# A change to a kernel

A Trainium2 kernel in Tile. Each change is traced through the code before it is run; then its result is given, and at the end why.

## The inputs

From the reference program:

~~~python
D_MODEL = 1024
BATCH = 1
SEQ = 1024
DEPTH = 1
N_META = 16
HEAD_DIM = 64
N_Q_HEADS = 8
N_KV_HEADS = 2
GQA_GROUP = N_Q_HEADS // N_KV_HEADS
ATTN_WIDTH = N_Q_HEADS * HEAD_DIM
KV_WIDTH = N_KV_HEADS * HEAD_DIM
WINDOW = 128
BLOCK = 128
CONV_WIDTH = D_MODEL // 2
CONV_TAPS = 31
N_BRANCHES = 2
REL_BUCKETS = 32
REL_MAX_DIST = 128
D_FF = 2816
FFN_TAPS = 3
LN_EPS = 1e-5
DEEPNORM_ALPHA = (2.0 * DEPTH) ** 0.25
DEEPNORM_BETA = (8.0 * DEPTH) ** -0.25
IN_COLS = ATTN_WIDTH + 2 * KV_WIDTH + 2 * CONV_WIDTH + N_BRANCHES * D_MODEL
kernel_name = "hybrid_conformer_swa_sink_gated"
_drawn_inputs = setup_inputs
def setup_inputs(seed: int = 0) -> dict:
    key = jax.random.key(seed)
    ks = jax.random.split(key, 24)
    def nrm(k, shape, s):
        return jax.random.normal(k, shape, jnp.float32) * s
    col_scale = jnp.ones((IN_COLS,), jnp.float32).at[
        ATTN_WIDTH + KV_WIDTH:ATTN_WIDTH + 2 * KV_WIDTH].set(DEEPNORM_BETA)
    return {
        "x": nrm(ks[0], (BATCH, SEQ, D_MODEL), 1.0),
        "meta_tokens": nrm(ks[1], (N_META, D_MODEL), 1.0),
        "in_ln_g": 1.0 + nrm(ks[2], (D_MODEL,), 0.02),
        "in_ln_b": nrm(ks[3], (D_MODEL,), 0.02),
        "rel_bias": nrm(ks[4], (REL_BUCKETS, N_Q_HEADS), 0.1),
        "w_in": nrm(ks[5], (DEPTH, D_MODEL, IN_COLS), D_MODEL ** -0.5) * col_scale,
        "b_in": nrm(ks[6], (DEPTH, IN_COLS), 0.01),
        "attn_sinks": nrm(ks[7], (DEPTH, N_Q_HEADS), 0.5),
        "w_attn_proj": nrm(ks[8], (DEPTH, ATTN_WIDTH, D_MODEL), ATTN_WIDTH ** -0.5 * DEEPNORM_BETA),
        "conv_dw": nrm(ks[9], (DEPTH, CONV_TAPS, CONV_WIDTH), CONV_TAPS ** -0.5),
        "conv_dw_b": nrm(ks[10], (DEPTH, CONV_WIDTH), 0.01),
        "conv_ln_g": 1.0 + nrm(ks[11], (DEPTH, CONV_WIDTH), 0.02),
        "conv_ln_b": nrm(ks[12], (DEPTH, CONV_WIDTH), 0.02),
        "w_conv_proj": nrm(ks[13], (DEPTH, CONV_WIDTH, D_MODEL), CONV_WIDTH ** -0.5 * DEEPNORM_BETA),
        "w_out": nrm(ks[14], (DEPTH, D_MODEL, D_MODEL), D_MODEL ** -0.5 * DEEPNORM_BETA),
        "ln1_g": 1.0 + nrm(ks[15], (DEPTH, D_MODEL), 0.02),
        "ln1_b": nrm(ks[16], (DEPTH, D_MODEL), 0.02),
        "ffn_w_up": nrm(ks[17], (DEPTH, D_MODEL, 2 * D_FF), D_MODEL ** -0.5 * DEEPNORM_BETA),
        "ffn_dw": nrm(ks[18], (DEPTH, FFN_TAPS, 2 * D_FF), FFN_TAPS ** -0.5),
        "ffn_dw_b": nrm(ks[19], (DEPTH, 2 * D_FF), 0.01),
        "ffn_w_down": nrm(ks[20], (DEPTH, D_FF, D_MODEL), D_FF ** -0.5 * DEEPNORM_BETA),
        "ln2_g": 1.0 + nrm(ks[21], (DEPTH, D_MODEL), 0.02),
        "ln2_b": nrm(ks[22], (DEPTH, D_MODEL), 0.02),
    }
def setup_inputs(seed=0):
    import zlib
    import numpy as np
    out = dict(_drawn_inputs(seed))
    spreads = {}
    factors = {'meta_tokens': 4.318,
     'in_ln_g': 2.769,
     'in_ln_b': 2.976,
     'rel_bias': 8.0,
     'b_in': 8.0,
     'attn_sinks': 64.0,
     'w_attn_proj': 3.868,
     'conv_dw_b': 25.983,
     'conv_ln_g': 62.82,
     'conv_ln_b': 64.0,
     'ln1_g': 7.747,
     'ln1_b': 7.767,
     'ffn_dw_b': 27.079,
     'ln2_g': 20.568,
     'ln2_b': 21.279}
    for name, (base, spread) in spreads.items():
        noise = np.random.default_rng([zlib.crc32(name.encode()), seed]).standard_normal(out[name].shape)
        drawn = base * np.exp(spread * noise) if base else spread * noise
        out[name] = __import__('jax').numpy.asarray(drawn.astype(out[name].dtype))
    for name, factor in factors.items():
        out[name] = (out[name] * factor).astype(out[name].dtype)
    return out
~~~

## The kernel

This version passes the check below. Parts that the changes do not touch are left out, as marked.

~~~python
from contextlib import ExitStack, contextmanager
import numpy as np
import concourse.bass as bass
import concourse.tile as tile
from concourse import mybir
from concourse._compat import with_exitstack
import concourse._compat as _compat
def _quiet(msg, *args, **kwargs):
    pass
_compat.warn_once_per_call_stack = _quiet
_compat.log.warn_once_per_call_stack = _quiet
try:
# ... lines 13 to 15 left out
F = mybir.dt.float32
R = mybir.dt.float32r
# ... lines 18 to 20 left out
P = 128
D = 1024
KC = D // P
NMETA = 16
S = 1024
# ... lines 26 to 28 left out
HD = 64
NH = 8
NKV = 2
# ... lines 32 to 37 left out
NB = S // P
# ... lines 39 to 58 left out
J_BAND, J_META, J_META0, J_METAQ, J_LEN = 0, 384, 400, 544, 564
def bias_table():
# ... lines 61 to 64 left out
    e = np.zeros((33, J_LEN), np.float32)
    for j in range(J_LEN):
# ... lines 67 to 79 left out
_W = (58 + 2 * KC, NH, 176, P, TAPS * CH)
COLS = [(sum(_W[:i]), sum(_W[:i + 1])) for i in range(len(_W))]
N_COLS = sum(_W)
@with_exitstack
def tile_hybrid_layer(
    ctx: ExitStack, tc: tile.TileContext,
    x, meta_tokens, cols_in, table_in, ln0_in, w_z, w_ab, w_out, ln1_in, w_up, w_down, ln2_in, out,
):
    nc = tc.nc
    PSUM = bass.MemoryType.PSUM
    def dram(ap, offset, dims):
        return bass.AP(tensor=ap.tensor, offset=ap.offset + offset, ap=[list(d) for d in dims])
    def load(o, i):
        return nc.sync.dma_start(out=o, in_=i)
    def store(o, i):
        return nc.scalar.dma_start(out=o, in_=i)
    def f32(ap):
        return ap.bitcast(F)
    def after(ins, first):
        tc.add_manual_dep(ins.ins, first.ins.name, mybir.DependencyInfo(
            mybir.DependencyClass.NoSync, mybir.DependencyReason.SCHED_ONLY), reason="order of work")
    @contextmanager
    def rank(p):
        saved = tc.cur_priority
        tc.cur_priority = p
        yield
        tc.cur_priority = saved
    const = ctx.enter_context(tc.tile_pool(name="const", bufs=1, side="left"))
    wraw_p = ctx.enter_context(tc.tile_pool(name="wraw", bufs=2, side="left"))
    wsp_p = ctx.enter_context(tc.tile_pool(name="wsp", bufs=2, side="left"))
    small = ctx.enter_context(tc.tile_pool(name="small", bufs=4, side="left"))
    const2 = ctx.enter_context(tc.tile_pool(name="const2", bufs=1, side="left"))
    constr = ctx.enter_context(tc.tile_pool(name="constr", bufs=1, side="right"))
    arena = ctx.enter_context(tc.tile_pool(name="arena", bufs=1, side="left"))
    dpool = ctx.enter_context(tc.tile_pool(name="scratch", bufs=1, space=bass.MemoryType.DRAM))
    FA = arena.tile([P, 6144], F, name="FA")
    RHC = arena.tile([P, KC * T], R, name="RHC")
    RHO = arena.tile([P, KC * T], R, name="RHO")
    OB = arena.tile([P, 4 * U], F, name="OB")
    v1d = dpool.tile([NH, J_LEN], F, name="v1d")
    vd = dpool.tile([P, NH, J_LEN], F, name="vd")
    kd = dpool.tile([P, T], F, name="kd")
    qd = dpool.tile([P, 2 * 4 * U], F, name="qd")
    rd = dpool.tile([NH, S], F, name="rd")
    sgd = dpool.tile([2, KC, P, U], F, name="sgd")
    h0d = dpool.tile([U, D], F, name="h0d")
    h1d = dpool.tile([S, D], F, name="h1d")
    fd = dpool.tile([FC, P, S], F, name="fd")
    td, sd = (dpool.tile([FH, P, 4 * 512], F, name=n) for n in ("td", "sd"))
    ps_stack = ExitStack()
    pat = ps_stack.enter_context(tc.tile_pool(name="pat", bufs=1, space=PSUM, reuse_waits="tile"))
    qsp_stack = ExitStack()
    qsp = qsp_stack.enter_context(tc.tile_pool(name="qsp", bufs=2, side="right", reuse_waits="tile"))
    start = ExitStack()
    sp = start.enter_context(tc.tile_pool(name="start", bufs=1, side="right", reuse_waits="tile"))
    eps = const2.tile([P, 1], F, name="eps")
    nsink = const2.tile([P, 2 * NH], F, name="nsink")[:, :NH]
    with rank(0):
        nc.vector.memset(eps, EPS)
        nc.scalar.activation(nsink[:, 0:1], eps, AF.Abs_reciprocal_sqrt)
    xm = sp.tile([P, D], F, name="xm")
    with rank(0):
        nc.gpsimd.memset(xm[32:64], 0.0)
        nc.gpsimd.memset(xm[64:96], 0.0)
    with rank(-1):
        for i in range(2):
            store(xm[i * NMETA:(i + 1) * NMETA], meta_tokens)
    xt = []
    def load_x(j):
        t = sp.tile([P, D], F, name=f"x{j}", tag="x", bufs=8)
        load(t, x[0, j * P:(j + 1) * P, :])
        xt.append(t)
    for j in range(NB):
        with rank((10, 11, 15, 17, 18, 20, 21, 22)[j]):
            load_x(j)
    tc.cur_priority = RK_START
    n_right, n_kept = COLS[2][0], COLS[-1][0]
    colr = constr.tile([P, n_right], F, name="colr")
    coll = const.tile([P, n_kept - n_right + 24], F, name="coll")[:, :n_kept - n_right]
    with rank(12):
        load(coll, cols_in[:, n_right:n_kept])
        load(colr, cols_in[:, :n_right])
    colA, sink = (colr[:, a:b] for a, b in COLS[:2])
# ... lines 163 to 171 stand in the diff
    b0col = lambda k: colA[:, 38 + k:39 + k]
    cdwb = lambda c: colA[:, 46 + c:47 + c]
    clng = lambda c: colA[:, 50 + c:51 + c]
    clnb = lambda c: colA[:, 54 + c:55 + c]
    g1col = lambda k: colA[:, 58 + k:59 + k]
    b1col = lambda k: colA[:, 66 + k:67 + k]
    ffw = lambda t, c: cff[:, t * 44 + c:t * 44 + c + 1]
    def ones_of(pool, behind=None, dtype=R):
        t = pool.tile([P, P], dtype, name="ones", tag="ones", bufs=1)
        if dtype is F:
            ins = nc.vector.memset(t, 1.0 / CW)
        else:
            ins = nc.vector.tensor_scalar(t, ident, 0.0, 1.0 / CW, OP.mult, OP.add)
        if behind is not None:
            after(ins, behind)
        return t
    ones = ones_of(sp, dtype=F)
    qb = const2.tile([P, 4], F, name="qb")
    half_ = constr.tile([P, 1], F, name="half")
    nc.vector.memset(half_, 0.5)
    def ln_stats(srcs, pool=None, tag="", bufs=4, behind=None, half_stats=None):
        pool = pool or small
        J = len(srcs)
        n = max(n for _, n in srcs)
        mv = pool.tile([P, J, 2], F, name="mv", tag="mv" + tag, bufs=bufs)
        if any(m < n for _, m in srcs):
            nc.vector.memset(mv, 1.0)
        for j, (src, m) in enumerate(srcs):
            st = half_stats or small.tile([P, 2, 6], F, name="st")
            for i in range(0 if half_stats is None else 2, 2):
                ins = nc.vector.bn_stats(st[:m, i, :], src[:, i * 512:(i + 1) * 512])
                if behind is not None:
                    after(ins, behind)
                    behind = None
            nc.vector.bn_aggr(mv[:m, j], st[:m].rearrange("p a b -> p (a b)"))
        sd = pool.tile([P, 2, J], F, name="sd", tag="sd" + tag, bufs=bufs)
        t_, r_ = (sd[:n, i] for i in range(2))
        var = mv[:n, :, 1]
        nc.scalar.activation(r_, var, AF.Abs_reciprocal_sqrt, bias=eps[:n], scale=1.0)
        nc.vector.scalar_tensor_tensor(t_, var, EPS, r_, OP.add, OP.mult)
        nc.vector.scalar_tensor_tensor(t_, t_, -0.5, r_, OP.mult, OP.mult)
        nc.vector.scalar_tensor_tensor(r_, t_, 1.5, r_, OP.add, OP.mult)
        return [(mv[:m, j, 0:1], r_[:m, j:j + 1]) for j, (_, m) in enumerate(srcs)]
    def h0(k, hl, a, b):
        o = k * ZA if a < ZA else KC * ZA + k * ZN - ZA
        return (RHO, RHC)[hl][:, o + a:o + b]
    gb = sp.tile([P, 2, D], F, name="gb")
    load(gb[:, :, :].rearrange("p a b -> p (a b)"), dram(ln0_in, 0, [[0, P], [1, 2 * D]]))
    gb_scaled = []
    def residual(src, mu, rs, n, first, dst):
        if not gb_scaled:
            gb_scaled.append(1)
            after(nc.vector.tensor_scalar(gb, gb, ALPHA, None, OP.mult), last_split[3])
        src = src[:n]
        nc.vector.scalar_tensor_tensor(src, src, mu[:n], gb[:n, 0], OP.subtract, OP.mult)
        nc.vector.scalar_tensor_tensor(src, src, rs[:n], gb[:n, 1], OP.mult, OP.add)
        load(dst, src[first:n])
    tc.cur_priority = RK_QKV
    def wraw(shape):
        return wraw_p.tile(shape, F, name="wr", tag="wr")
    def split(raw, hi, lo, behind=None):
        ins = nc.scalar.copy(hi, raw)
        if behind is not None:
            after(ins, behind)
        return nc.vector.tensor_tensor(lo, raw, f32(hi), OP.subtract)
    def chunks(t):
        return [t[:, o:o + D].rearrange("p (k c) -> p k c", k=KC) for o in W_AT]
    def wsp(dtype=R):
        return wsp_p.tile([P, W_LEN], dtype, name="w", tag="w")
    def wsp_flat(dtype=R):
        t = wsp(dtype)
        return [t[:, o:o + D] for o in W_FLAT]
    fills, cin_done, gate_mm, gate_last = [0], [], {}, []
    last_fill, last_split, z_last = [], [], []
    def weights(shape, fill):
        fills[0] += 1
        n = fills[0]
        own = n == 3
        raw = OB[:, 0:D].rearrange("p (k c) -> p k c", k=KC) if own else wraw(shape)
        with rank({1: 13, 2: 16, 3: 19, 4: 23}.get(n, RK_SPLIT)):
            last_fill.append(fill(raw))
        hi, lo = chunks(sp.tile([P, W_LEN], R, name="w3") if own else wsp())
        if n <= 3:
            return hi, lo, raw
        with rank(RK_SPLIT):
            last_split.append(split(raw, hi, lo))
            if n == 7:
                after(last_split[-1], cin_done[-1])
        return hi, lo
    def product(ps, terms, behind=None):
        n = len(terms)
        for i, (ah, al, bh, bl) in enumerate(terms):
            ins = nc.tensor.matmul(ps, al, bh, start=i == 0, stop=False)
            if i == 0 and behind is not None:
                after(ins, behind)
# ... lines 267 to 269 left out
    def z_group(wt, g, a, b, evac):
        hi, lo = wt
        ps = pat.tile([P, 512], F, name="ps_z", tag="mm", bufs=3)
        last = product(ps[:, :b - a], [(hi[:, k], lo[:, k], h0(k, 0, a, b), h0(k, 1, a, b)) for k in range(KC)],
                       z_last[-1] if z_last else None)
        z_last.append(last)
        with rank(RK_EVAC):
# ... lines 277 to 281 left out
    def in_cols(m):
        return lambda raw: load(raw, w_z[m])
# ... lines 284 to 290 left out
    def k_evac(g, a, b, ps):
        t = stage(b - a)
        nc.scalar.activation(t, ps, AF.Identity, bias=bcol(4), scale=1.0)
        store(kd[:, a:b], t)
# ... lines 295 to 299 left out
    def q_evac(r):
        def evac(g, a, b, ps):
# ... lines 302 to 306 left out
            for hl, (put, x) in enumerate(((store, f32(h)), (load, f32(l)))):
# ... lines 308 to 318 left out
    def in_order():
        done = []
        def put(ins):
            if done:
                after(ins, done[-1])
            done.append(ins)
            return ins
        return put, done
    (dv, dv_done), (ac, ac_done), (pe, pe_done) = (in_order() for _ in range(3))
    V = nc.vector
# ... lines 329 to 332 left out
    def stat(t, *js):
        J = len(tokens[t])
        if t not in norms:
            norms[t] = [sp.tile([P, J, 2], F, name=f"mv{t}")] + [sp.tile([P, J], F, name=f"{n}{t}") for n in "trm"]
        for j in js:
            x_, n = src_of(j)
            st_ = small.tile([P, 2, 6], F, name="st")
            for i in range(2):
                dv(V.bn_stats(st_[:n, i], x_[:, i * 512:(i + 1) * 512]))
            dv(V.bn_aggr(norms[t][0][:n, tokens[t].index(j)], st_[:n].rearrange("p a b -> p (a b)")))
    def scales():
        dv(V.tensor_scalar(qb, colA[:, 0:4], HD ** -0.5, None, OP.mult))
        dv(V.tensor_scalar(colA[:, 10:30], colA[:, 10:30], 0.5, None, OP.mult))
        dv(V.tensor_scalar(nsink, sink, -1.0, None, OP.mult))
    half_st = {}
    c15 = sp.tile([P, 1], F, name="c15")
    nc.vector.memset(c15, 1.5)
    def half_stat(t, j, i):
        if t not in norms:
            norms[t] = [sp.tile([P, len(tokens[t]), 2], F, name=f"mv{t}")] + [
                sp.tile([P, len(tokens[t])], F, name=f"{n}{t}") for n in "trm"]
        if i == 0:
            half_st[j] = small.tile([P, 2, 6], F, name="st")
        dv(V.bn_stats(half_st[j][:, i], xt[j][:, i * 512:(i + 1) * 512]))
        if i == 1:
            dv(V.bn_aggr(norms[t][0][:, tokens[t].index(j)], half_st[j][:, :].rearrange("p a b -> p (a b)")))
# ... lines 359 to 362 left out
    def newton(t):
        n = src_of(tokens[t][0])[1]
        mv, t_, r_, m_ = (x_[:n] for x_ in norms[t])
        stt = V.scalar_tensor_tensor
        dv(stt(t_, mv[:, :, 1], EPS, r_, OP.add, OP.mult))
        dv(stt(t_, t_, -0.5, r_, OP.mult, OP.mult))
        dv(stt(r_, t_, 1.5, r_, OP.add, OP.mult))
        dv(stt(m_, mv[:, :, 0], -1.0, r_, OP.mult, OP.mult))
# ... lines 371 to 382 left out
    def norm(t, j, on_dve, halves=(0, 512)):
        x_, n = src_of(j)
        i = tokens[t].index(j)
        mv, t_, r_, m_ = norms[t]
        if halves[0] == 0:
            xns[j] = sp.tile([P, D], F, name="xn", tag="xn", bufs=4) if j >= 0 else xm
        to = xns[j] if j >= 0 else xm[96:]
        for a in halves:
            if on_dve:
                dv(V.tensor_scalar(to[:, a:a + 512], x_[:, a:a + 512], r_[:n, i:i + 1], m_[:n, i:i + 1], OP.mult, OP.add))
            else:
                ac(nc.scalar.activation(to[:, a:a + 512], x_[:, a:a + 512], AF.Identity, bias=m_[:n, i:i + 1],
                                        scale=r_[:n, i:i + 1]))
        if halves[-1]:
            later.append((x_, mv[:n, i, 0:1], r_[:n, i:i + 1], n, j))
    GT = [(-1, 0, 1), (2, 3, 4), (5, 6, 7)]
    turned, tms = {}, {}
    def turns(g, *ks):
        n = len(GT[g])
        c = HG[g][1] - HG[g][0]
        at = {}
        for k in ks:
            at[k] = pat.tile([P, 512], F, name="ps_h0", tag="st"[k % 2], bufs=2)
            turned[g, k] = at[k][:, n * P - c:n * P]
        for tiles in (GT[g][:2], GT[g][2:]):
            for k in ks:
                for j in tiles:
                    i = GT[g].index(j)
                    pe(nc.tensor.transpose(at[k][:, i * P:(i + 1) * P], xns[j][:, k * P:(k + 1) * P], ident))
    def scaled(g, *ks):
        a, b = HG[g]
        for k in ks:
            tm = FA[:, 1044 + 272 * k:][:, :272] if g == 0 else sp.tile([P, 384], F, name="tm", tag="tm", bufs=5)
            ac(nc.scalar.activation(tm, turned[g, k], AF.Identity, bias=b0col(k), scale=g0col(k)))
            tms[g, k] = tm
    def high(g, *ks, on_dve=False):
        a, b = HG[g]
        for k in ks:
            if on_dve:
                dv(V.tensor_copy(h0(k, 0, a, b), tms[g, k]))
            else:
                ac(nc.scalar.copy(h0(k, 0, a, b), tms[g, k]))
    def low(g, *ks):
        a, b = HG[g]
        for k in ks:
            dv(V.tensor_tensor(h0(k, 1, a, b), tms[g, k], f32(h0(k, 0, a, b)), OP.subtract))
    def parts(g, *ks):
        for k in ks:
            high(g, k, on_dve=True)
            low(g, k)
    first = [weights([P, KC, P], in_cols(m)) for m in (4, 5, 0)]
    evacs0 = [k_evac, v_evac, q_evac(0)]
    def whigh(i):
        ac(nc.scalar.copy(first[i][0], first[i][2]))
    def wlow(i):
        hi, lo, raw = first[i]
        last_split.append(dv(V.tensor_tensor(lo, raw, f32(hi), OP.subtract)))
    sums0 = {}
    def span(i, g):
        a, b = HG[g]
        return (U0 if i == 2 and g == 0 else a), b
    def z_first(g, tiles, *ks, raw=False):
        for i in tiles:
            a, b = span(i, g)
            if ks[0] == 0:
                sums0[i] = pat.tile([P, 512], F, name="ps_z", tag="mm", bufs=3)[:, :b - a]
        for k in ks:
            for i in tiles:
                a, b = span(i, g)
                hi, lo, w = first[i]
                if raw:
                    pe(nc.tensor.matmul(sums0[i], w[:, k], tms[g, k][:, a - HG[g][0]:], start=k == 0, stop=k == KC - 1))
                    continue
                for j, (w, hl) in enumerate(((lo, 0), (hi, 0), (hi, 1))):
                    ins = nc.tensor.matmul(sums0[i], w[:, k], h0(k, hl, a, b), start=k + j == 0,
                                           stop=k == KC - 1 and j == 2)
                    if j == 0:
                        pe(ins)
                    pe_done.append(ins)
    def evac(g, *tiles):
        for i in tiles:
            a, b = span(i, g)
            with rank(RK_EVAC):
# ... lines 466 to 473 stand in the diff
    norm(0, -1, False, (0,))
    stat(1, 0)
    stat(1, 1)
    table(1)
    norm(0, -1, False, (512,))
    newton(1)
    norm(1, 0, True)
    norm(1, 1, False)
    scales()
    turns(0, 0, 1, 2, 3)
    stat(2, 2)
    scaled(0, 0)
    z_first(0, (0,), 0, raw=True)
    for k in range(4):
        scaled(0, k + 1)
        turns(0, k + 4)
        z_first(0, (0,), k + 1, raw=True)
    parts(0, 0)
    scaled(0, 5, 6, 7)
    z_first(0, (0,), 5, 6, 7, raw=True)
    evac(0, 0)
    stat(2, 3)
    stat(2, 4)
    table(2)
    whigh(1)
    z_first(0, (1,), *range(8), raw=True)
    evac(0, 1)
    newton(2)
    norm(2, 2, True)
    norm(2, 4, True)
    whigh(2)
    norm(2, 3, False)
    wlow(2)
    high(0, *range(1, 8))
    low(0, *range(1, 8))
    turns(1, 0, 1, 2, 3)
    scaled(1, 0, 1, 2, 3)
    z_first(0, (2,), *range(8))
    evac(0, 2)
    wlow(1)
    turns(1, 4, 5, 6, 7)
    stat(3, 5)
    high(1, 0, 1, 2, 3)
    low(1, 0, 1)
    scaled(1, 4)
    half_stat(3, 6, 0)
    low(1, 2)
    scaled(1, 5)
    high(1, 4)
    half_stat(3, 6, 1)
    low(1, 3)
    scaled(1, 6)
    high(1, 5)
    half_stat(3, 7, 0)
    low(1, 4)
    scaled(1, 7)
    high(1, 6, 7)
    half_stat(3, 7, 1)
    low(1, 5)
    table(3)
    low(1, 6, 7)
    whigh(0)
    wlow(0)
    newton(3)
    norm(3, 5, True)
    norm(3, 6, False)
    norm(3, 7, True)
    for k in range(8):
        z_first(1, (1, 2), k)
    evac(1, 1, 2)
    z_first(1, (0,), 0, 1, 2)
    turns(2, 0, 1, 2, 3)
    scaled(2, 0, 1, 2, 3)
    parts(2, 0, 1, 2, 3)
    z_first(1, (0,), 3, 4, 5)
    turns(2, 4, 5, 6, 7)
    scaled(2, 4, 5, 6, 7)
    parts(2, 4, 5, 6, 7)
    z_first(1, (0,), 6, 7)
    evac(1, 0)
    for i in range(3):
        z_first(2, (i,), *range(8))
        evac(2, i)
# ... lines 557 to 565 stand in the diff
    wt_c1 = weights([P, KC, P], in_cols(11))
    tc.cur_priority = RK_RESID
    for src, mu, rs, n, j in later:
        if j >= 0:
            residual(src, mu, rs, n, 0, h0d[2 + j * P:2 + (j + 1) * P, :])
        else:
            residual(src, mu, rs, NMETA, U0, h0d[0:2, :])
    start.close()
    att = ExitStack()
    cp = att.enter_context(tc.tile_pool(name="cin", bufs=2, side="right", reuse_waits="tile"))
    cdw = cp.tile([P, TAPS * CH], F, name="cdw", tag="cdw", bufs=1)
    cdw_in = load(cdw, cols_in[:, n_kept:])
    ap = att.enter_context(tc.tile_pool(name="att", bufs=1, side="right", reuse_waits="tile"))
    Kx = [ap.tile([P, NB, 144], R, name=f"kx{g}") for g in range(NKV)]
    V = ap.tile([P, NB, NKV, 2, HD], R, name="v")
    vm = ap.tile([P, NKV, 2, HD], R, name="vm")
    pmTs = [ap.tile([P, 512], R, name=f"pmT{i}") for i in range(2)]
    bias = ap.tile([P, NH, 272], F, name="bias")
    bias0 = ap.tile([P, NH, 16], F, name="bias0")
    biasq = ap.tile([2, NH, 16], F, name="biasq")
    L8 = NH * J_LEN
    tc.cur_priority = RK_QKV + 1000
    acc = [FA[:, a:a + U] for a in (0, T, T + U, T + 2 * U)]
    def conv_chunk(c):
        sig = {}
        def g_evac(g, a, b, ps):
            sig[g] = stage(b - a)
            nc.scalar.activation(sig[g], ps, AF.Tanh, bias=bcol(10 + c), scale=0.5)
            nc.scalar.activation(sig[g], sig[g], AF.Identity, bias=half_, scale=0.5)
        gate_last.append(z_tile(in_cols(10 + c), ZG, g_evac, wt_c1 if c == 1 else None))
        cin = cp.tile([P, 16 + T], F, name="cin", tag="cin")
        nc.vector.memset(cin[:, 0:16], 0.0)
        def v_evac2(g, a, b, ps):
            cin_done.append(nc.vector.scalar_tensor_tensor(cin[:, 16 + a:16 + b], ps, bcol(6 + c), sig[g],
                                                           OP.add, OP.mult))
        z_tile(in_cols(6 + c), ZG, v_evac2)
        def taps():
            with rank(RK_CONV + c * 100):
                for j in range(TAPS):
                    wc = cdw[:, j * CH + c:j * CH + c + 1]
                    if j == 0:
                        nc.vector.tensor_scalar(acc[c], cin[:, j:j + U], wc, cdwb(c), OP.mult, OP.add)
                    else:
                        nc.vector.scalar_tensor_tensor(acc[c], cin[:, j:j + U], wc, acc[c], OP.mult, OP.add)
        return taps
    def gate_tile(i):
        b2, m = divmod(i, KC)
        def gate_evac(g, a, b, ps):
            t = stage(b - a)
            nc.scalar.activation(t, ps, AF.Tanh, bias=bcol(14 + i), scale=0.5)
            store(sgd[b2, m, :, a - U0:b - U0], t)
        gate_mm[i] = z_tile(in_cols(14 + i), TG, gate_evac)
    tc.cur_priority = RK_QKV + 2000
    ins = load(vd, dram(v1d, 0, [[0, P], [J_LEN, NH], [1, J_LEN]]))
    after(ins, last_fill[-1])
    after(ins, cdw_in)
    load(bias[:, :, 0:P], dram(vd, 127, [[L8 - 1, P], [J_LEN, NH], [1, P]]))
    load(bias[:, :, 144:272], dram(vd, 127 + P, [[L8 - 1, P], [J_LEN, NH], [1, P]]))
    load(bias[:, :, P:144], dram(vd, J_META, [[L8, P], [J_LEN, NH], [1, 16]]))
    load(bias0, dram(vd, J_META0 + 127, [[L8 - 1, P], [J_LEN, NH], [1, 16]]))
    load(biasq, dram(vd, J_METAQ + 1, [[L8 - 1, 2], [J_LEN, NH], [1, 16]]))
    tc.cur_priority = RK_QKV + 4000
    conv_chunk(1)()
    taps = conv_chunk(0)
    tc.cur_priority = RK_QKV + 5000
    cin8 = cin_done[-1]
    ones = ones_of(cp, cin8)
    vmT = ap.tile([P, 64], F, name="vmT")
    for t in (f32(vm[64:]), f32(pmTs[0][64:]), f32(pmTs[1][64:]), vmT):
        after(nc.vector.memset(t, 0.0), cin8)
    for g in range(NKV):
        kr = FA[:, T + U + g * T:T + U + (g + 1) * T]
        for h in range(2):
            load(kr[h * HD:(h + 1) * HD, :T], kd[g * HD:(g + 1) * HD, :])
        for lo in (0, 64):
            for o, i in ((Kx[g][lo:, :, 16:144], kr[lo:, 16:T].rearrange("p (n c) -> p n c", c=P)),
                         (Kx[g][lo:, :, 0:16], kr[lo:, 0:16].unsqueeze(1).to_broadcast([P - lo, NB, 16]))):
                if lo == 0:
                    ins = nc.vector.tensor_copy(o, i)
                else:
                    ins = nc.vector.tensor_tensor(o, i, f32(o), OP.subtract)
                after(ins, cin8)
# ... lines 648 to 652 left out
    ps = pat.tile([P, 512], F, name="ps_vm", tag="t", bufs=2)
    after(nc.tensor.transpose(ps[:64, :P], vmT, ident), q1[-1])
# ... lines 655 to 657 left out
    for q4 in range(2):
        ps = pat.tile([P, 512], F, name="ps_v4", tag="t", bufs=2)
        for i in range(4):
            c = NMETA + (q4 * 4 + i) * P
            after(nc.tensor.transpose(ps[:, i * P:(i + 1) * P], vT[:, c:c + P], ident), q1[-1])
        src = ps[:, :].rearrange("p (n g d) -> p n g d", g=2, d=HD)
        for g in range(NKV):
            hi, lo = (V[:, q4 * 4:q4 * 4 + 4, g, i] for i in range(2))
# ... lines 666 to 670 left out
    def load_q(g, i):
        n = P if i else P + 2
        t = ap.tile([P, 8 * (P + 2)], R, name="qt", tag="qt", bufs=3)[:, :8 * n]
        for h in range(2):
            load(f32(t[h * HD:(h + 1) * HD]), dram(qd, g * HD * 8 * U + q_at(i), [[8 * U, HD], [1, 8 * n]]))
# ... lines 676 to 680 left out
    ps = pat.tile([P, 512], F, name="ps_s2", tag="t", bufs=2)
    for h in range(NH):
# ... lines 683 to 685 left out
        if h == 0:
            after(ins, gate_mm[0][-1])
        nc.tensor.matmul(o, q0[g][1][:, r, 0:2], Kx[g][:, 0, 0:16], start=False, stop=True)
    s2 = ap.tile([2, NH, 16], F, name="s2")
    nc.vector.tensor_tensor(s2, ps[:2, :P].rearrange("p (h m) -> p h m", m=16), biasq, OP.add)
    m2 = ap.tile([2, 4, NH], F, name="m2")
    nc.vector.tensor_reduce(m2[:, 0], s2, AX.X, OP.max)
    nc.vector.scalar_tensor_tensor(m2[:, 0], m2[:, 0], -1.0, nsink[:2], OP.mult, OP.min)
    nc.vector.tensor_tensor(s2, s2, m2[:, 0].unsqueeze(2).to_broadcast([2, NH, 16]), OP.add)
# ... lines 695 to 700 left out
    nc.vector.tensor_tensor(s2, s2, m2[:, 3].unsqueeze(2).to_broadcast([2, NH, 16]), OP.mult)
# ... lines 702 to 705 left out
    def meta_turned(pm, n):
        ps = pat.tile([P, 512], F, name="ps_pm", tag="t", bufs=2)
        for r in range(4):
            nc.tensor.transpose(ps[:64, r * P:(r + 1) * P], pm[:, r, :], ident)
        pmTs.append(pmTs.pop(0))
# ... lines 711 to 723 left out
    after(nc.vector.memset(pm, 0.0), cin_done[-1])
    for g in range(NKV):
        pm_split(pm, 2, g, s2[:, g * 4:(g + 1) * 4, :])
    ps = pat.tile([P, 512], F, name="ps_o", tag="o", bufs=1)
# ... lines 728 to 731 left out
    rall = ap.tile([P, NB, NH], F, name="rall")
    def weights_out(blocks):
        a, n = blocks[0], len(blocks) * NH
        ps = pat.tile([P, 512], F, name="ps_r", tag="t", bufs=2)
# ... lines 736 to 738 left out
        store(dram(rd, a * P, [[P, len(blocks)], [S, NH], [1, P]]), t[:n])
    for i in range(NB):
# ... lines 741 to 745 left out
        for g in range(NKV):
# ... lines 747 to 752 left out
            for r in range(4):
                ps = pat.tile([P, 512], F, name="ps_s", tag="s", bufs=2)
# ... lines 755 to 775 left out
            for c, kb in bands:
                ps = pat.tile([P, 512], F, name="ps_t", tag="t", bufs=2)
# ... lines 778 to 783 left out
                pts.append((g, kb, ph, pl))
        pmT = meta_turned(pm, P)
        for g in range(NKV):
            po = pat.tile([P, 512], F, name="ps_o", tag="o", bufs=1)
            mine = [t[1:] for t in pts if t[0] == g]
            for j, (kb, ph, pl) in enumerate(mine):
                nc.tensor.matmul(po, lhs_v(V[:, kb, g]), ph, start=j == 0, stop=False)
                nc.tensor.matmul(po, lhs_v(V[:, kb, g]), pl, start=False, stop=False)
# ... lines 792 to 797 left out
    for o in order:
# ... lines 799 to 802 left out
        if o == "c3":
            csum = cp.tile([P, 16 + T], F, name="csum", tag="cin")[:, :U]
            with rank(RK_EVAC):
# ... lines 806 to 812 left out
    for g, (a, b) in enumerate(UG):
        with rank(RK_EVAC):
            means[g] = pat.tile([P, 512], F, name="ps_m", tag="st"[g % 2], bufs=2)
            ins = nc.tensor.matmul(means[g][:, :b - a], ones, ch[:, a:b], start=True, stop=False)
            after(ins, gate_mm[10][0])
# ... lines 818 to 837 left out
    def pin(ins):
        if pinned:
            after(ins, pinned[-1])
        pinned.append(ins)
# ... lines 842 to 847 left out
    def cln_var(g):
# ... lines 849 to 859 left out
        sums[g] = pat.tile([P, 512], F, name="ps_m", tag="st"[g % 2], bufs=2)
        nc.tensor.matmul(sums[g][:, :n], ones, hi, start=True, stop=False)
        nc.tensor.matmul(sums[g][:, :n], ones, lo, start=False, stop=True)
    def cln_rstd(g):
        n = UG[g][1] - UG[g][0]
        pv_, r_, t_ = sums[g][:, :n], temp(n), temp(n)
        roots.append(nc.scalar.activation(r_, pv_, AF.Abs_reciprocal_sqrt, bias=eps, scale=1.0))
# ... lines 867 to 871 left out
    def cln_scale(g):
        a, b = UG[g]
        for c in range(CH):
            y = acc[c][:, a:b]
            pin(dve.tensor_tensor(y, y, rstd[g], OP.mult))
            silus.append(nc.scalar.activation(y, y, AF.Silu, bias=clnb(c), scale=clng(c)))
# ... lines 878 to 893 left out
    with rank(RK_EVAC):
        for r in range(4):
            for g in range(NKV):
                load(inverse[r][g * HD:(g + 1) * HD], dram(rd, (g * 4 + r) * S, [[0, HD], [1, S]]))
# ... lines 898 to 906 left out
    for ins in silus:
        after(ins, roots[2])
# ... lines 909 to 939 left out
    def prep_wo(k, raw=None, behind=None):
# ... lines 941 to 946 left out
        if raw is None:
            raw = wraw([P, D])
            load(raw, w_out_v[k])
# ... lines 950 to 963 left out
    for m in range(KC):
        hi, lo = weights([P, KC, P], lambda raw: load(raw, w_ab[m]))
        def branch(i, g, tag, bufs):
            a, b = PG[g]
            ps = pat.tile([P, 512], F, name="ps_p", tag=tag, bufs=bufs)
# ... lines 969 to 972 left out
        def merge(g, psa, psb):
            a, b = PG[g]
            n = b - a
            with rank(RK_EVAC):
                t = gslot()[:, :, :n]
                ins = load(t, dram(sgd, m * P * U + a, [[U, P], [KC * P * U, 2], [1, n]]))
# ... lines 979 to 991 left out
        if m < KC - 1:
            for g in range(4):
                last_gate, last_act = merge(g, branch(0, g, "mm", 3), branch(1, g, "t", 2))
        else:
            pa = [branch(0, g, "mm", 3) if g < 3 else branch(0, g, "s", 2) for g in range(4)]
            for g in range(4):
                last_gate, last_act = merge(g, pa[g], branch(1, g, "t", 2))
        if m in (2, 3):
            raw = (FA[:, 4112:5136], OB[:, 3072:4096])[m - 2]
            load(raw, w_out_v[m + 2])
            prep_wo(m + 2, raw, last_act)
        if m < 4:
            early.append(FA[:, E_AT[m]:E_AT[m] + 1024])
            after(load(early[m], w_out_v[m]), last_gate)
# ... lines 1006 to 1027 left out
    def line(ins):
        if lined:
            after(ins, lined[-1])
        lined.append(ins)
# ... lines 1032 to 1036 left out
    def bsplit(sub, q, src, cs=slice(None)):
        with rank(RK_SUMS):
# ... lines 1039 to 1041 left out
            if (sub, q) in ((0, BT2), (0, BT4), (0, BT1), (0, BT3)):
                if high:
                    after(ins, high[-1])
                high.append(ins)
            line(nc.vector.tensor_tensor(lo, src, f32(hi), OP.subtract))
    def bsub(out, x, y, cs=slice(None)):
        with rank(RK_SUMS):
# ... lines 1049 to 1069 left out
    def out_rows(i, between=(), work=()):
        n, u = (P, 2 + i * P) if i >= 0 else (2, 0)
        if n == P:
# ... lines 1073 to 1075 left out
            load(whole, h0d[u:u + n, :])
# ... lines 1077 to 1083 left out
        for half in range(2):
            hs = slice(half * 512, half * 512 + 512)
            ps = pat.tile([P, 512], F, name="ps_w", tag="mm", bufs=3)
            if n == P:
                last = product(ps, [(mixed(i, k, 0), mixed(i, k, 1), wo[k][0][:, hs], wo[k][1][:, hs])
                                    for k in order], turned)
                with rank(RK_TURN):
# ... lines 1091 to 1103 left out
        if n < P:
            q = FA[:4, 0:1024]
            load(q[0:2], h0d[0:2, :])
            nc.vector.tensor_tensor(r, r, q[0:2], OP.add)
            load(q[0:2], whole[2:4])
            nc.vector.tensor_tensor(r, r, q[0:2], OP.add)
        with rank(RK_TURN):
# ... lines 1111 to 1114 left out
        if n == P:
            load(h1d[u - 2:u - 2 + P, :], r)
        return whole, n, ins
    def turn(i, r, n, ins, banks=None, behind=None, upper=False):
        with rank(RK_TURN):
            for j, k0 in enumerate((4, 0) if upper else (0, 4)):
                ps = banks[j] if banks else pat.tile([P, 512], F, name="ps_h", tag="s", bufs=2)
                for k in range(4):
                    ins = nc.tensor.transpose(ps[:, k * P:(k + 1) * P], r[:, (k0 + k) * P:(k0 + k + 1) * P], ident)
                    if behind:
                        after(ins, behind[-1])
                        behind.append(ins)
# ... lines 1127 to 1143 left out
    def wsplit(src):
# ... lines 1145 to 1155 left out
        elif ring_next[0] <= 10:
            after(ins, formed[0])
        return hi, lo
    def w_rows(c):
        raws = [wraw([P, D]) for _ in range(2)]
        for m, raw in zip((FC + c, c), raws):
            load(raw, w_up[m].rearrange("p k c -> p (k c)"))
# ... lines 1163 to 1189 left out
    def w_ahead(n):
        while len(w_ready) < n:
# ... lines 1192 to 1194 left out
            w_ready.append(w)
    def w_first(n):
        with rank(RK_SUMS):
            w_ahead(n)
    def edges():
        for h in range(2):
            with rank(RK_TURN):
# ... lines 1202 to 1208 left out
    for i in (3, -1, 7, 2, 6, 0, 4, 1, 5):
# ... lines 1210 to 1214 left out
        if i == 7:
            ahead.append(two)
# ... lines 1217 to 1248 left out
    def f_out(c, h, gate, t):
        nc.vector.tensor_tensor(t, t, gate, OP.mult)
        f_stores.append(load(fd[c, :, h * 512:(h + 1) * 512], t))
# ... lines 1252 to 1258 left out
    def sums_load(i):
        t, j = SM[i], i % FH
        for h in range(2):
            after(load(t[h], (w_dn_v if i < FH else fd)[j + h * FH]),
                  loads[-1] if loads else f_stores[-1])
    def sums_form(i, behind=None):
# ... lines 1265 to 1278 left out
        after(ins, behind)
        for h in range(2):
            load((td if i < FH else sd)[j, :, h * 1024:(h + 1) * 1024], t[h])
# ... lines 1282 to 1284 left out
    for c in range(FC):
        V4, X, Z, Y = (pup.tile([P, 1024], F, name=n, tag=n) for n in ("pw", "px", "pz", "py"))
        passes = ((1,), (0,)) if c == 0 else ((0, 1),)
        for subs in passes:
# ... lines 1289 to 1293 left out
            def prod(q, bank, first):
# ... lines 1295 to 1299 left out
                for sub in subs:
                    o = bank[:, 254 + SUB[sub][0]:254 + SUB[sub][1]]
                    for k in range(4):
                        ks = slice(k * P, (k + 1) * P)
                        for j, (x, hl) in enumerate(((ah, 0), (ah, 1), (al, 0))):
                            ins = nc.tensor.matmul(o, x[:, ks], bmat(sub, q, hl, k), start=first and k + j == 0,
                                                   stop=k == 3 and j == 2, skip_group_check=not first)
                            if k + j == 0 and last_mm:
                                after(ins, last_mm[-1])
                    last_mm.append(ins)
            def tt(*x):
                with rank(RK_CHAIN):
                    return nc.vector.tensor_tensor(*x)
            def copy(*x):
                with rank(RK_CHAIN):
                    copied.append(nc.scalar.copy(*x))
# ... lines 1316 to 1323 left out
            if not last:
# ... lines 1325 to 1328 left out
                formed.append(lined[-1])
# ... lines 1330 to 1370 left out
    def operand_load(i, src, j, n, raws, places):
# ... lines 1372 to 1375 left out
        ins = load(raw.rearrange("p (n c) -> p n c", c=512), src(j, n))
        after(ins, loads[-1] if loads else f_stores[-5])
        loads.append(ins)
        return raw, n, places[i % len(places)]
    def operand(raw, n, at):
# ... lines 1381 to 1383 left out
        los.append(nc.vector.tensor_tensor(lo, raw, f32(hi), OP.subtract))
        if len(los) > 1:
            after(los[-1], evacs.pop() if evacs else los[-2])
        return hi, lo
    def down_operands():
# ... lines 1389 to 1393 left out
        def begin(i, f, w, j, n):
            ready.append((operand_load(i, f, j, n, F_RAW, F_AT), operand_load(i, w, j, n, W_RAW, W_DN)))
# ... lines 1396 to 1415 left out
    with rank(RK_SPLIT):
        d_ahead()
    def down(banks, first, done, by_tile=0, same=False):
# ... lines 1419 to 1433 left out
        for i in range(4):
            if last:
                mms(i, last, n == 0, True)
            with rank(RK_EVAC):
                ins = done(i)
        if same:
            evacs.append(ins)
# ... lines 1441 to 1447 left out
    def gain_rows(i):
        for t in range(2):
            after(load(gains[2 * i + t], dram((ln1_in, ln2_in)[i], t * D, [[0, P], [1, D]])), loads[-1])
        if i == 0:
            nc.vector.tensor_scalar(b1, b1, ALPHA, None, OP.mult)
    def residual_row(i, half):
# ... lines 1454 to 1458 left out
        after(load(r, h1d[i * P:(i + 1) * P, hs]), loads[-1])
        after(nc.vector.scalar_tensor_tensor(r, r, ALPHA, g1[:, hs], OP.mult, OP.mult), los[-1])
        nc.vector.tensor_tensor(r, r, b1[:, hs], OP.add)
    def do(f, *x):
        extra.append(lambda: f(*x))
# ... lines 1464 to 1482 left out
    def norm_out(t):
        r, (g2, b2_) = rows[t], gains[2:]
        (mu, rs), = ln_stats([(r, P)], half_stats=stats[t])
        for half in range(2):
# ... lines 1487 to 1490 left out
            load(out[0, t * P:(t + 1) * P, hs], a)
# ... lines 1492 to 1506 left out
def packed(i):
    def by_channel(*vs):
        return np.concatenate([np.reshape(v, (-1, P)) for v in vs]).T
    def heads(a):
        n = a.shape[1:]
        return a.reshape((NKV, NH // NKV, HD) + n).swapaxes(0, 1).reshape((CW,) + n)
# ... lines 1513 to 1517 left out
    cols = np.concatenate([
        by_channel(heads(b_in[:CW]), b_in[CW:], i["in_ln_g"], i["in_ln_b"], i["conv_dw_b"], i["conv_ln_g"],
                   i["conv_ln_b"], i["ln1_g"][0], i["ln1_b"][0]),
        np.broadcast_to(i["attn_sinks"], (P, NH)), by_channel(i["ffn_dw"], i["ffn_dw_b"]), np.eye(P, dtype=np.float32),
        by_channel(i["conv_dw"])], axis=1)
    rel = np.concatenate([i["rel_bias"], np.full((1, NH), NEG, np.float32)])
# ... lines 1524 to 1534 left out
def kernel(**inputs):
# ... lines 1536 to 1539 left out
    for name, a in packed(inputs).items():
        a = np.ascontiguousarray(a)
        arrays[f"in_{name}_dram"] = a
        args.append(nc.dram_tensor(f"in_{name}_dram", a.shape, mybir.dt.from_np(a.dtype), kind="ExternalInput").ap())
    args.append(nc.dram_tensor("out_0_dram", (1, S, D), F, kind="ExternalOutput").ap())
# ... lines 1545 to 1548 left out
~~~

## The check

Each version is built for the chip and then run in the instruction-level simulator with its race detector on. The run must end, and the outputs must be finite and agree with the reference within bounds. A version can fail by a data race, a semaphore race, a deadlock, NaN or inf, wrong values, a read of memory that it has not written, or a refusal by the build. The simulator fills memory that was never written with NaN and refuses most reads of bytes that still belong to an earlier tile. Tile gives a tile its slot at its first write; tiles of one tag take their slots in the order in which the code first writes them, while other ready work may be reordered; a deadlock over slots is found when the kernel is built.

## Change 1, to the kernel above

~~~diff
--- before.py
+++ after.py
@@ -163,9 +163,9 @@
     cff, ident = (coll[:, a - n_right:b - n_right] for a, b in COLS[2:-1])
     tab = sp.tile([P, J_LEN + NH], F, name="tab")
     with rank(0):
-        nc.gpsimd.memset(tab, 0.0)
-    with rank(25):
-        load(tab[:33], table_in)
+        nc.vector.memset(tab, 0.0)
+    with rank(1):
+        store(tab[:33], table_in)
     def bcol(m):
         return colA[:, m:m + 1]
     g0col = lambda k: colA[:, 30 + k:31 + k]
@@ -466,8 +466,13 @@
                 evacs0[i](g, a, b, sums0[i])
     tc.cur_priority = RK_START
     warm = pat.tile([P, 512], F, name="ps_w", tag="o")
-    for i in range(20):
+    for i in range(16):
         pe(nc.tensor.matmul(warm[:, :P], ones, ones, start=True, stop=True))
+    ps_v = []
+    for a, b in ((0, 400), (400, J_LEN)):
+        ps = pat.tile([P, 512], F, name="ps_v", tag="o" if a == 0 else "t", bufs=1 if a == 0 else 2)
+        pe(nc.tensor.matmul(ps[:NH, :b - a], tab[:, J_LEN:], tab[:, a:b], start=True, stop=True))
+        ps_v.append((a, b, ps))
     stat(0, -1)
     table(0)
     newton_act(0)
@@ -557,9 +562,7 @@
     first_nm = dv_done[-1]
     tc.cur_priority = RK_RESID + 1000
     vrow = sp.tile([P, J_LEN + 104], F, name="vrow")[:NH, :J_LEN]
-    for a, b in ((0, 400), (400, J_LEN)):
-        ps = pat.tile([P, 512], F, name="ps_v", tag="o" if a == 0 else "t", bufs=1 if a == 0 else 2)
-        after(nc.tensor.matmul(ps[:NH, :b - a], tab[:, J_LEN:], tab[:, a:b], start=True, stop=True), pe_done[-1])
+    for a, b, ps in ps_v:
         after(nc.vector.tensor_copy(vrow[:, a:b], ps[:NH, :b - a]), first_nm)
     load(v1d, vrow)
     tc.cur_priority = RK_QKV + 3000
~~~

### Trace

1. The diff, hunk by hunk.
- Hunk 1: the zero fill of `tab` moves from GpSimd to VectorE at rank 0. The load of `tab[:33]` moves from the sync queue at rank 25 to the scalar queue (`store`) at rank 1. Buffer: SBUF `tab`, 128 by `J_LEN + NH` = 572 floats.
- Hunk 2: 16 warm-up matmuls in place of 20, into `warm` (PSUM tag "o"). After them come two matmuls into two new-position tiles `ps_v`, tags "o" (bufs 1) and "t" (bufs 2). Both go through `pe(...)` and are kept in list `ps_v`.
- Hunk 3: the two old allocations and matmuls at `RK_RESID + 1000` go. The copies into `vrow` remain, still with `after(..., first_nm)`, and iterate over `ps_v`.

2. Hunk 1, writer and reader of `tab`. `nc.vector.memset(tab, 0.0)` writes all 128 partitions and `store(tab[:33], table_in)` overwrites 33 of them. Could the DMA land before the memset? They overlap in one tile, so Tile records a write-after-write dependency and generates the semaphore. Both matmuls read `tab` later and depend on both writers. `store` is `nc.scalar.dma_start(out=o, in_=i)`, a plain same-dtype copy, which the Trainium skill permits on the ACT queue. Rows 33 to 127 are zero when read. This closes.

3. Hunk 2, operand legality. `lhsT` is `tab[:, J_LEN:]`, K = 128 by M = 8. `rhs` is `tab[:, 0:400]`, then `tab[:, 400:564]`. The outputs are `ps[:8, :400]` and `ps[:8, :164]`, both within one 2 KiB bank (512 floats). Each has `start=True, stop=True`, so no accumulation carries over. The expressions are the removed ones unchanged; only their place differs. Legal.

4. PSUM banks. Pool `pat` has tag "mm" with 3, "s" with 2, "t" with 2 and "o" with 1, which is 8 banks, the whole PSUM. No tag gains a slot, so space does not change. It also means that no spare bank exists if a tile is held for long.

5. Tag "o". `warm` is first written by the first of 16 warm-up matmuls and nothing reads it, so its slot frees after the sixteenth. The first `ps_v` tile (0 to 400) takes that one slot next. Its next user is `ps_o`, written in code after the `vrow` copies. Does anything between need "o"? The printed `turns`, `z_first` and `evac` use "s", "t" and "mm" only. Holding "o" through the start phase therefore meets no printed claimant.

6. Tag "t", two slots, T0 and T1. The second `ps_v` tile (400 to 564) is first written here by `pe(nc.tensor.matmul(...))`, before any transpose. Call it VT; it takes T0. When does it leave? Its only reader is `nc.vector.tensor_copy(vrow[:, a:b], ps[:NH, :b - a])`, which carries `after(..., first_nm)` with `first_nm = dv_done[-1]`. That line stands after `evac(2, i)`, so it names the last VectorE instruction of the ordered chain. The chain includes `parts(2, 4, 5, 6, 7)`, whose `low` goes through `dv`. T0 is therefore held until after the third group's splits.

7. Does the chain behind `first_nm` really need the transposes? `dv` links every instruction to the preceding one with `after(ins, done[-1])`. `parts(0, 0)` reads `tms[0, 0]`, written by `scaled(0, 0)` from `turned[0, 0]`, the first transposes' bank. Hence `first_nm`, and the VT copy, come after group 0's transposes have been read.

8. First use of tag "t" afterwards: `turns(0, 0, 1, 2, 3)`. The tag expression is `"st"[k % 2]`:
- k = 0 takes "s", slot 0.
- k = 1 takes "t"; T1 is free, so it takes T1.
- k = 2 takes "s", slot 1.
- k = 3 takes "t"; T0 holds VT and T1 holds k = 1.
In the version before, VT did not yet exist, so k = 1 and k = 3 had T0 and T1.

9. Can k = 3 wait until k = 1 finishes? The order of the writes is `for tiles in (GT[g][:2], GT[g][2:])`, then `for k in ks`, then `for j in tiles`. With `GT[0] = (-1, 0, 1)` the issue list is:
- transposes 1 and 2: k = 0, tiles -1 and 0;
- 3 and 4: k = 1, tiles -1 and 0;
- 5 and 6: k = 2, tiles -1 and 0;
- 7 and 8: k = 3, tiles -1 and 0;
- 9 to 12: k = 0, 1, 2, 3, tile 1.
Each goes through `pe`, which makes it follow the one before. Transpose 10 completes k = 1's bank and comes after transpose 7, the first write of k = 3.

10. Release of T1. k = 1's bank is read by `scaled(0, 1)`, whose source `turned[0, 1]` is columns `n * P - c` to `n * P`, that is 384 - 272 = 112 to 384 if `tm`'s 272 is the group's width. The read spans tile 1's columns 256 to 384, so it needs transpose 10. T1 therefore cannot free before transpose 10, and transpose 10 cannot issue before transpose 7.

11. Release of T0. It needs the `vrow` copy, which needs `first_nm`, which needs `parts(0, 0)`. That needs `scaled(0, 0)`, which reads tile 1's part of k = 0's bank, written by transpose 9. Transpose 9 follows transposes 7 and 8 in the `pe` chain.

12. Is there a way out by reordering? Ready work may be reordered, but the `pe` and `after` links are explicit edges that a schedule has to honour. VT's write precedes the transposes both in `pe` order and in tag order, so k = 1 or k = 3 cannot overtake it. Rank cannot help, because the waits are dependencies and slots. Transpose 7 waits for a "t" slot, and both slots wait for instructions behind transpose 7. The cycle closes on every schedule.

13. Remaining place, hunk 3. Dropping `after(matmul, pe_done[-1])` removes the old placement behind the start phase. In that version VT was written after all transposes, when the "t" slots were turning over freely. The `vrow` columns still get 400 and 164 values from the right tiles, and `load(v1d, vrow)` is unchanged. No value fault appears here.

14. Forecast. The operands, the `tab` writes and the "o" slot all close. The fault is the long life of the second `ps_v` tile in tag "t": it leaves one slot, while `turns(0, 0, 1, 2, 3)` keeps two "t" banks open at once. It is certain rather than timing dependent, and it comes before anything runs, as a slot deadlock found when the kernel is built.

Verdict before the run: it deadlocks (chance of passing: 3 in 100).

### Result

The version deadlocked.

~~~text
DeadlockException: Deadlock detected!
Tile wr_695 (needed by I-696, InstDMACopy from kernel.py::93) is waiting for a slot of tag 'wr' (without tag= or offset=, a tile's tag is its name) of pool 'wraw' (bufs=2); all of that tag's slots are held by wr_143, wr_146.
Tile ps_h0_219 (needed by I-226, InstMatmult from kernel.py::411) is waiting for a slot of tag 't' of pool 'pat' (bufs=2); all of that tag's slots are held by ps_h0_217, ps_v_170.
If the tiles on a line above must be live at the same time, raise bufs= for their tag or give some of them another tag.
  line 1548, in kernel: with tile.TileContext(nc, schedule_with_timeline_sim=True) as tc:
~~~

## Trying a fix

Steps 6 to 12 found this: `ps_h0_219` is bank k = 3 in tag 't', `ps_h0_217` is k = 1, and `ps_v_170` is VT. The repair must free VT without `first_nm`; `wr_695`, behind `wr_143` and `wr_146`, is likely a consequence.

~~~diff
--- before.py
+++ after.py
@@ -564,5 +564,5 @@
     vrow = sp.tile([P, J_LEN + 104], F, name="vrow")[:NH, :J_LEN]
     for a, b, ps in ps_v:
-        after(nc.vector.tensor_copy(vrow[:, a:b], ps[:NH, :b - a]), first_nm)
+        nc.vector.tensor_copy(vrow[:, a:b], ps[:NH, :b - a])
     load(v1d, vrow)
     tc.cur_priority = RK_QKV + 3000
~~~

Each copy now needs only its matmul and its own `vrow` bytes, so VectorE can take it while transpose 7 waits, and VT's slot returns. The early matmuls stay, and no tile, tag or space total changes. The late place in code and the low priority delay the copy but form no cycle. The risk is a scheduler that does not reach the copy, or a second fault in left-out lines; both seem small. Chance of passing: 85 in 100.

The patched version passed the check.

The run confirms that the order of the copies behind `first_nm` closed the slot cycle; the patched version was not run on a chip. It cures the fault and keeps the early matmuls, the scalar-queue load and the 16 warm-up matmuls. It gives up the order behind `first_nm` for both copies, although only the copy of columns 400 to 564 held a "t" slot; freeing that copy alone is another place to mend. Freeing VT early was not the only possible repair: its matmul could have stayed behind the transposes, as in the first kernel; this was not run with the rest of the change. The patch touches no `wr` tile and the build then ends, so the `wr` line was a consequence.

## Why change 1 failed

The rule comes from the code's `bufs=2` and its ordering chains, and from the message: a tile keeps its slot until its last use has run, so no use of it may wait, through any edge, on work that needs that slot.

The first kernel was protected because its two matmuls stood in the code after every `turns` call and also carried `after(..., pe_done[-1])`; both put the tile's first write after the ordered transposes.

On a chip. The build stops while the instructions are being ordered, so no program exists and nothing reaches a chip.

The trace in hindsight. The forecast of a deadlock was right. Steps 6 to 12 decided it, and they hold; step 9's issue list makes the first k = 3 write the seventh transpose, and step 12 names it as the one that waits. The trace did not foresee the `wr` line, which is a further wait. Step 5 rested on printed users of "o" only; the patched version frees both copies from `first_nm`, so its pass does not test holding "o" through the start phase. Step 10 took `HG[0]`'s width from `tm`'s 272, since `HG` is left out.

To carry over. When a matmul into a shared PSUM tag is moved earlier but its evacuation stays late, count the tag's slots against the tiles held open in between, and check whether the late reader waits, through ordering edges, on the instruction that needs the slot.
